# A change to a kernel

A Trainium2 kernel in raw Bass. Each change is traced through the code before it is run; then its result is given, and at the end why.

## The inputs

From the reference program:

~~~python
D_MODEL = 2048
BATCH = 1
SEQ = 128
DEPTH = 2
DEC_BATCH = 1
DEC_SEQ = 128
PAST_LEN = 128
GRID_W = 64
HEAD_DIM = 128
H_A = 6
H_B = 6
KV_B = 2
REP_B = H_B // KV_B
G_C = 4
C_GROUP = 128
W_A = H_A * HEAD_DIM
W_B = H_B * HEAD_DIM
W_C = G_C * C_GROUP
MIX_WIDTH = W_A + W_B + W_C
NA_ROWS = 8
NA_COLS = 16
WIN = 128
BLK = 128
CHUNK = 128
D_FF = -(-8 * D_MODEL // (3 * 256)) * 256
N_MOD = 6
ROPE_BASE = 10000.0
NORM_EPS = 1e-6
ATTN_SCALE = HEAD_DIM ** -0.5
Q_A = 0
K_A = Q_A + W_A
V_A = K_A + W_A
Q_B = V_A + W_A
K_B = Q_B + W_B
V_B = K_B + KV_B * HEAD_DIM
U_C = V_B + KV_B * HEAD_DIM
V_C = U_C + W_C
IN_WIDTH = V_C + W_C
kernel_name = 'hybrid_prefix_diffusion_step'
_drawn_inputs = setup_inputs
def setup_inputs(seed: int = 0) -> dict:
    key = jax.random.key(seed)
    ks = jax.random.split(key, 26)
    def nrm(k, shape, s):
        return jax.random.normal(k, shape, jnp.float32) * s
    D = D_MODEL
    return {
        'x_prompt': nrm(ks[0], (BATCH, SEQ, D), 1.0),
        'x_sample': nrm(ks[1], (DEC_BATCH, DEC_SEQ, D), 1.0),
        'cache_a_k': nrm(ks[2], (DEC_BATCH, DEPTH, H_A, PAST_LEN, HEAD_DIM), 1.0),
        'cache_a_v': nrm(ks[3], (DEC_BATCH, DEPTH, H_A, PAST_LEN, HEAD_DIM), 1.0),
        'cache_b_k': nrm(ks[4], (DEC_BATCH, DEPTH, KV_B, PAST_LEN, HEAD_DIM), 1.0),
        'cache_b_v': nrm(ks[5], (DEC_BATCH, DEPTH, KV_B, PAST_LEN, HEAD_DIM), 1.0),
        'c': nrm(ks[6], (DEC_BATCH, D), 1.0),
        'c_ctx': nrm(ks[7], (D,), 1.0),
        'mod_w': nrm(ks[8], (DEPTH, D, N_MOD * D), 0.5 * D ** -0.5),
        'mod_b': nrm(ks[9], (DEPTH, N_MOD * D), 0.02),
        'norm_mix_pre': 1.0 + nrm(ks[10], (DEPTH, D), 0.05),
        'norm_mix_post': 1.0 + nrm(ks[11], (DEPTH, D), 0.05),
        'norm_ffn_pre': 1.0 + nrm(ks[12], (DEPTH, D), 0.05),
        'norm_ffn_post': 1.0 + nrm(ks[13], (DEPTH, D), 0.05),
        'w_in': nrm(ks[14], (DEPTH, D, IN_WIDTH), D ** -0.5),
        'w_out': nrm(ks[15], (DEPTH, MIX_WIDTH, D), MIX_WIDTH ** -0.5),
        'rpb_a': nrm(ks[16], (DEPTH, H_A, 2 * NA_ROWS - 1, 2 * NA_COLS - 1), 0.3),
        'sink_b': nrm(ks[17], (DEPTH, KV_B, REP_B), 1.0),
        'gmlp_ln_g': 1.0 + nrm(ks[18], (DEPTH, W_C), 0.05),
        'gmlp_ln_b': nrm(ks[19], (DEPTH, W_C), 0.02),
        'gmlp_w': nrm(ks[20], (DEPTH, G_C, CHUNK, CHUNK), CHUNK ** -0.5),
        'gmlp_b': 1.0 + nrm(ks[21], (DEPTH, G_C, CHUNK), 0.1),
        'w_gate': nrm(ks[22], (DEPTH, D, D_FF), D ** -0.5),
        'w_up': nrm(ks[23], (DEPTH, D, D_FF), D ** -0.5),
        'w_down': nrm(ks[24], (DEPTH, D_FF, D), D_FF ** -0.5),
    }
def setup_inputs(seed=0):
    import zlib
    import numpy as np
    out = dict(_drawn_inputs(seed))
    spreads = {}
    factors = {'norm_mix_post': 2.707,
     'norm_ffn_post': 2.92,
     'rpb_a': 5.05,
     'sink_b': 8.0,
     'gmlp_ln_g': 4.256,
     'gmlp_ln_b': 8.0,
     'cache_b_k': 2.89}
    for name, (base, spread) in spreads.items():
        noise = np.random.default_rng([zlib.crc32(name.encode()), seed]).standard_normal(out[name].shape)
        drawn = base * np.exp(spread * noise) if base else spread * noise
        out[name] = __import__('jax').numpy.asarray(drawn.astype(out[name].dtype))
    for name, factor in factors.items():
        out[name] = (out[name] * factor).astype(out[name].dtype)
    return out
~~~

## The kernel

This version passes the check below. Parts that the changes do not touch are left out, as marked.

~~~python
from contextlib import ExitStack
import numpy as np
import concourse.bass as bass
from concourse import mybir
F32 = mybir.dt.float32
F32R = mybir.dt.float32r
ALU = mybir.AluOpType
ACT = mybir.ActivationFunctionType
AX_X = mybir.AxisListType.X
P = 128
D = 2048
KD = D // P
DEPTH = 2
CH = 512
ND = D // CH
# ... lines 16 to 24 left out
NMODC = 6 * D // CH
SCALE = float(P) ** -0.5
# ... lines 27 to 30 left out
UNIT = KD // KB
# ... lines 32 to 48 left out
def edge_of(l, which):
    return 2 * l + which
# ... lines 51 to 77 left out
BANKS = ["A0", "A1", "B0", "B1", "M", "X0", "X1", "T"]
# ... lines 79 to 110 left out
class Plan:
    def __init__(self):
        self.unit, self.mod, self.use = 0, 0, dict.fromkeys(BANKS, 0)
        self.fills, self.fill = dict.fromkeys(BANKS, 0), {}
        self.at = {}
# ... lines 116 to 120 left out
        for l in range(DEPTH):
# ... lines 122 to 126 left out
            self.takes(["B0", "B1"], W_INC // 2 if l else ND * W_INC // 2)
# ... lines 128 to 131 left out
            self.takes(["A0", "A1", "B0", "B1"], ND // 2)
            self.mods(MOD_OUT + 1)
            self.pre(l, 1)
            for g, (_, n) in enumerate(GROUPS):
                self.mark((l, "up", g))
                self.unit += 2 * n
                self.takes(["A0", "A1", "B0", "B1", "X0", "X1"], n)
# ... lines 139 to 142 left out
                self.takes(["A0", "A1", "B0", "B1"], ND // 2)
    def mark(self, key):
        self.at[key] = (self.unit, self.mod, dict(self.use))
# ... lines 146 to 148 left out
    def takes(self, banks, n):
        for b in banks:
            self.use[b] += n
            if b in ("X0", "X1", "T"):
                self.fills[b] += n
    def take(self, bank):
        self.use[bank] += 1
        self.fills[bank] += 1
        self.fill[(bank, self.use[bank] - 1)] = self.fills[bank]
        return bank, self.use[bank] - 1
# ... lines 159 to 188 left out
def build_program(nc, a):
    plan = Plan()
    TOTAL = plan.unit * UNIT
# ... lines 192 to 195 left out
    with ExitStack() as ctx:
        def sem(name):
            return ctx.enter_context(nc.semaphore(name))
        def sb(name, shape, dt=F32, at=ctx):
            return at.enter_context(nc.sbuf_tensor(name, shape, dt))
        bank = {b: ctx.enter_context(nc.psum_tensor(f"bank_{b}", [P, CH], F32)) for b in BANKS}
# ... lines 202 to 206 left out
        x = sb("x", [P, 2, D])
        xt_hi = sb("xt_hi", [P, KD, 2 * P], F32R)
        with ExitStack() as until_mix:
            gate_ffn = sb("gate_ffn", [P, 2, D], F32, until_mix)
        xt_lo = sb("xt_lo", [P, KD, 2 * P], F32R)
        ffn = ExitStack()
        with ExitStack() as until_ffn:
            gate_mix = sb("gate_mix", [P, 2, D], F32, until_ffn)
# ... lines 215 to 217 left out
        f = sb("f", [P, 2, D], F32, ffn)
# ... lines 219 to 222 left out
        gate_at = [gate_mix, gate_ffn]
# ... lines 224 to 247 left out
        ssq = sb("ssq", [P, 2, ND])
# ... lines 249 to 274 left out
        freed = {b: sem(f"freed_{b}") for b in BANKS}
# ... lines 276 to 283 left out
        w_used = sem("w_used")
        half_done = sem("half_done")
# ... lines 286 to 300 left out
        sq_ready = sem("sq_ready")
# ... lines 302 to 336 left out
        def z_complete(engine, l):
            for b in ("A0", "A1", "B0", "B1"):
                engine.wait_ge(freed[b], plan.at[(l, "att")][2][b] + 1)
        def sq_count(l, which):
            return 8 + 16 * edge_of(l, which)
        def last_edge(l, which):
            return edge_of(l, which) == 2 * DEPTH - 1
# ... lines 344 to 349 left out
        def _(sp):
# ... lines 351 to 363 left out
            def piece(u, ph, src):
# ... lines 365 to 368 left out
                if u * UNIT + ph in MOD_FETCH:
                    v, i = MOD_FETCH[u * UNIT + ph]
                    mod_piece(ring_piece(v=v, i=i), v // 6, i % KD, v % 6 * D + i // KD * KB * CH)
            def chunk(u, w, row0, col, pieces=UNIT, ph=0):
                for j in range(pieces):
                    piece(u, ph + j, w[row0 + j * KB * P:row0 + (j + 1) * KB * P, bass.ds(col, CH)])
            def mod_chunk(m, l, js=range(UNIT), col=None):
                for j in js:
# ... lines 377 to 382 left out
                    else:
                        lv, v = divmod(vector_of(m), 6)
                        mod_piece(q, lv, ND * (m % ND) + j // 2, v * D + j % 2 * KB * CH)
# ... lines 386 to 414 left out
            for l in range(DEPTH):
                if l:
                    u, m, _ = plan.at[(l, "win")]
# ... lines 418 to 424 left out
                u, m, _ = plan.at[(l, "out")]
                w = a["w_out"][l]
                first_unit(u, w, 0)
                for step, _, m_att in plan.at[(l, "attention")]:
# ... lines 429 to 436 left out
                first_unit(plan.at[(l, "up", 0)][0], a["w_gate"][l], 0)
                for g, (c0, n) in enumerate(GROUPS):
                    u, _, _ = plan.at[(l, "up", g)]
# ... lines 440 to 444 left out
                    u, m, _ = plan.at[(l, "down", g)]
# ... lines 446 to 451 left out
                if l + 1 < DEPTH:
                    first_unit(plan.at[(l + 1, "win")][0], a["w_in"][l + 1], 0)
            sp.wait_ge(kv_stored, 16 * 4 * DEPTH)
            for s in range(2):
                for n in range(ND):
                    c = slice(n * CH, (n + 1) * CH)
# ... lines 458 to 461 left out
        def _(pool):
            own = [0]
            def link(ins):
                own[0] += 1
                ins.then_inc(pool_own, 1)
                pool.wait_ge(pool_own, own[0])
# ... lines 468 to 493 left out
            def gate_store(l, which):
                i = 2 * l + which
                bk, n = plan.at[(l, "gate_use", which)]
# ... lines 497 to 499 left out
            def gate_load(l, which):
                rows = gate_rows[2 * l + which].rearrange("(s k) c -> s (k c)", s=2)
                for s in range(2):
                    load(gate_at[which][:, s, :], rows[s:s + 1, :].broadcast_to([P, D]), gate_loaded)
            def edge_powers(l, which):
                k = 1 + 4 * edge_of(l, which)
# ... lines 506 to 513 left out
            for l in range(DEPTH):
                pool.wait_ge(xt_ready, xt_count(l, 0))
                pool.wait_ge(w_used, (plan.at[(l, "win")][0] + 4) * UNIT)
# ... lines 517 to 536 left out
                pool.tensor_tensor(turned_b[:], zb, rope[:, 0:1, :].broadcast_to([P, 8, P]), ALU.mult).then_inc(pool_own, 1)
                for i in range(2):
                    for j in range(2):
                        ins = pool.tensor_tensor(c5[:, j::2, i, :], z5[:, j::2, 1 - i, :],
                                                 sn[:, j:j + 1, i, :].broadcast_to([P, 8, 32]), ALU.mult)
                        ins.then_inc(pool_own, 1)
                own[0] += 5
                pool.wait_ge(pool_own, own[0])
                pool.tensor_tensor(turned_b[:], turned_b[:], crossed, ALU.add).then_inc(rope_ready, 1)
# ... lines 546 to 552 left out
                for step, banks, _ in plan.at[(l, "attention")]:
                    if step in (("value", 0), ("value", 1)):
                        for b, i in banks[-2:]:
                            pool.wait_ge(filled[b], plan.fill[(b, i)])
                    elif step == ("turn_c", 0):
                        pool.wait_ge(filled[banks[0][0]], plan.fill[banks[0]])
# ... lines 559 to 561 left out
                pool.wait_ge(w_used, plan.at[(l, "down", 2)][0] * UNIT)
# ... lines 563 to 565 left out
        def _(pe):
# ... lines 567 to 570 left out
            def dense(u, pair, i, hi, lo, nk=KD, ph=0, ready=None, m=None, behind={}, first=0, last=0):
# ... lines 572 to 574 left out
                for js in (range(first), range(first, n - last), range(n - last, n)):
                    together = js.start == first and js.stop == n - last
                    for streams in [(0, 1)] if together else [(0,), (1,)]:
                        for j in js:
# ... lines 579 to 586 left out
                            if streams[-1] == 0:
                                if j == n - 1:
                                    mm.then_inc(half_done, 1)
                                continue
                            mm.then_inc(w_used, 1)
# ... lines 592 to 605 left out
            def products(pair, k, hi, lo, slot, kb, nk=KD, first=0, last=None, streams=(0, 1)):
                for s in streams:
                    t = slice(s * P, (s + 1) * P)
# ... lines 609 to 613 left out
            def start():
# ... lines 615 to 619 left out
                use = plan.at[(0, "win")][2]
                for q in range(ND * QUARTER):
# ... lines 622 to 624 left out
                    pair = "AB"[e % 2]
                    if r % 2 == 0:
                        for s in range(2):
                            free(f"{pair}{s}", use[f"{pair}{s}"] + e // 2)
# ... lines 629 to 633 left out
                    mm.then_inc(w_used, 1)
# ... lines 635 to 684 left out
            def turn_x(l, which, i):
                s, b = turn_order(l, which)[i]
                pe.wait_ge(xn_ready, 8 * edge_of(l, which) + i + 1)
                turn(*plan.at[(l, "pre_uses", which)][i], [f[:, s, (4 * b + t) * P:(4 * b + t + 1) * P] for t in range(4)])
# ... lines 689 to 699 left out
            def gates(l, which):
                pe.wait_ge(gate_ready, 2 * l + which + 1)
                bk, i = plan.at[(l, "gate_use", which)]
# ... lines 703 to 705 left out
            def attention(l):
                got = {}
                for step, banks, m in plan.at[(l, "attention")]:
# ... lines 709 to 790 left out
            for l in range(DEPTH):
                u, m, use = plan.at[(l, "win")]
                def pair(i, ready=None):
                    dense(i * 2 + u, "A", i + use["A0"], xt_hi, xt_lo, ready=ready, m=i + m, behind=IN_FIRST,
                          first=APART if ready else 0)
                    dense(i * 2 + (u + 1), "B", i + use["B0"], xt_hi, xt_lo, m=i + m, behind=IN_SECOND)
                    mod_tail(i + m)
                if l:
                    pair(0, pre(l, 0))
                    for i in range(1, W_INC // 2):
                        pair(i)
                    dense(u + W_INC - 1, "A", use["A0"] + W_INC // 2, xt_hi, xt_lo)
                got = attention(l)
                u, m, use = plan.at[(l, "out")]
                for step, banks in got.items():
                    if step[0] in ("value", "turn_c"):
                        for b, i in banks[-2:]:
                            read(b, i)
                for i in range(ND):
                    at = {q % UNIT: mj for q, mj in OUT_MODS.items() if q // UNIT == i}
                    def burst(k, streams):
                        if k % KB == 0 and k // KB - 1 in at:
                            mi, js = at[k // KB - 1]
                            mod(m + mi, js)
                    dense(i + u, "AB"[i % 2], i // 2 + use["AB"[i % 2] + "0"], xt_hi, xt_lo, ready=burst,
                          last=APART if i == ND - 1 else 0)
                mod(m + MOD_OUT, range(UNIT // 2, UNIT))
                mod_tail(m + MOD_OUT)
                ready = pre(l, 1)
                for g, (c0, n) in enumerate(GROUPS):
                    u, _, use = plan.at[(l, "up", g)]
                    def turn_hidden(i):
                        for s in range(2):
# ... lines 824 to 829 stand in the diff
                        turn_hidden(i)
                    dense(u + 2 * n - 1, "B", use["B0"] + n - 1, xt_hi, xt_lo)
                    def hidden_first(k, streams):
                        if k == KB:
                            turn_hidden(n - 1)
                            if g == 1:
                                gates(l, 1)
                        hidden_ready(k, streams)
                    def hidden_ready(k, streams):
                        if k % 4 == 0:
                            for s in range(2):
                                read(f"X{s}", use[f"X{s}"] + k // 4)
                    u, _, use2 = plan.at[(l, "down", g)]
                    for i in range(ND):
                        p = "AB"[i % 2]
                        dense(u, p, use2[p + "0"] + i // 2, ht_hi, ht_lo, nk=4 * n, ph=2 * n * i,
                              ready=hidden_ready if i else hidden_first,
                              last=APART if g == len(GROUPS) - 1 and i == ND - 1 else 0)
        def ahead(split, u, ph=0, pieces=UNIT, between=None, leave=0, late=None):
            for j in range(pieces - leave):
                split(u, ph + LEAD + j)
                if late:
                    late(j)
                if between and j == pieces - 1 - max(leave, 1):
# ... lines 854 to 857 left out
        def _(act):
            n_sq = [0]
            n_hi = [0]
            def split(u, ph):
# ... lines 862 to 864 left out
                if not (isinstance(u, int) and u * UNIT + ph < RING):
                    act.wait_ge(w_used, u * UNIT + (ph - RING + 1))
                act.copy(whi[:, ph % RING], raw[:, ph % RING]).then_inc(hi_ready, 1)
# ... lines 868 to 871 left out
            def fill_of(b, i):
                act.wait_ge(filled[b], plan.fill.get((b, i), i + 1) if isinstance(i, int) else i + 1)
            def square(src, dst):
                if n_sq[0]:
                    act.wait_ge(sq_ready, n_sq[0])
                n_sq[0] += 1
                act.activation(junk[:], src, ACT.Square, accum_out=dst).then_inc(sq_ready, 1)
            def high(dst, src):
                n_hi[0] += 1
                act.copy(dst, src).then_inc(hi_x, 1)
# ... lines 882 to 886 left out
            def row(i):
                if i:
                    act.wait_ge(filled["T"], i)
                act.copy(mrow[:], bank["M"][:]).then_inc(mrow_ready, 1)
            def pre_scale(l, which, i):
# ... lines 892 to 895 left out
                bk, n = plan.at[(l, "pre_uses", which)][i]
                fill_of(bk, n)
                if b > 1:
                    act.wait_ge(xt_ready, xt_count(l, which) - 8 + order.index((s, b - 2)) + 1)
                for t in range(4):
                    k = 4 * b + t
                    ins = act.activation(xtmp[:, b % 2, s, t, :], bank[bk][:, t * P:(t + 1) * P], ACT.Identity,
                                         scale=scal[:, k, s:s + 1], bias=shift[:, k, s:s + 1])
                ins.then_inc(freed[bk], 1)
            def pre_high(l, which, i):
                s, b = turn_order(l, which)[i]
                bk, n = plan.at[(l, "pre_uses", which)][i]
                act.wait_ge(freed[bk], n + 2)
                high(xt_hi[:, 4 * b:4 * b + 4, s * P:(s + 1) * P], xtmp[:, b % 2, s])
            def pre_pair(l, which, i):
                pre_scale(l, which, i + 1)
                pre_high(l, which, i)
                pre_high(l, which, i + 1)
            def f_square(s, n):
                square(f[:, s, n * CH:(n + 1) * CH], ssq[:, s, n:n + 1])
            def turnover(l, which, u, ph, pieces, use, split, m=None):
                def x_squares(s):
                    for n in range(ND):
# ... lines 919 to 937 stand in the diff
                split(u, ph + pieces + 3)
                l2, w2 = l + which, 1 - which
                act.wait_ge(vec_ready, vec_count(l2, w2))
                pre_scale(l2, w2, 0)
                pre_high(l2, w2, 0)
                x_squares(1)
                pre_high(l2, w2, 1)
                pre_scale(l2, w2, 2)
                pre_high(l2, w2, 2)
                pre_high(l2, w2, 3)
            def pre_late(l, which, j):
                if j < 2:
                    pre_pair(l, which, 4 + 2 * j)
            def start():
                for m in range(2):
                    mod_row(m)
                act.wait_ge(vec_ready, 1)
                pre_pair(0, 0, 0)
                for q in range(ND * QUARTER):
                    n, r = divmod(q, QUARTER)
                    split(0, q + LEAD)
                    if n + 1 < ND and r in (5, 11):
                        mod_row(2 * n + 2 + (r == 11))
# ... lines 961 to 964 left out
            def attention(l):
                z_complete(act, l)
                for step, banks, m in plan.at[(l, "attention")]:
# ... lines 968 to 973 left out
                    elif kind in ("turn", "turn_ck", "turn_ws"):
# ... lines 975 to 977 left out
                        if b == "X0":
                            fill_of(b, i)
                            act.copy(dst[:, 4 * j:4 * j + 4, :], four(bank[b][:])).then_inc(freed[b], 1)
                    elif kind == "score":
# ... lines 982 to 985 left out
                        for (b, i), heads in zip(banks, score_banks(n)):
                            for j, h in enumerate(heads):
                                dst = prob[:, n % 2, h, 0:w]
                                src = dst if n == 2 else bank[b][:, j * w:(j + 1) * w]
                                ins = act.activation(dst, src, ACT.Exp, bias=nmax[:, n, h:h + 1],
                                                     scale=1.0 if n == 2 else SCALE, accum_out=den[:, n, h:h + 1])
                            if n != 2:
                                ins.then_inc(freed[b], 1)
                        if ty:
                            ins = act.activation(esink[:, n, :], esink[:, n, :], ACT.Exp)
                        ins.then_inc(exp_ready, 1) if ty or n == 2 else exp_last(n)
                    elif kind == "value":
                        n = step[1]
                        s, ty = divmod(n, 2)
                        for j, (b, i) in enumerate(banks[:-2]):
                            if b == "X0":
                                fill_of(b, i)
                                k = min(4, NH * (1 + s) - 4 * j)
                                act.copy(pt[:, 4 * j:4 * j + k, :], four(bank[b][:])[:, 0:k, :]).then_inc(freed[b], 1)
# ... lines 1005 to 1016 left out
            act.wait_ge(freed["X0"], 2)
            act.activation(silu_c[:].rearrange("p c t -> p (c t)"), vcols[:, 3 * P:3 * P + 2 * KD],
                           ACT.Silu).then_inc(silu_ready, 1)
            for j in range(LEAD):
                split(0, j)
            act.wait_ge(x_loaded, 32)
            for n in range(ND):
                for s in range(2):
                    square(x[:, s, n * CH:(n + 1) * CH], ssx[:, s, n:n + 1])
            start()
            for l in range(DEPTH):
                u, m, _ = plan.at[(l, "win")]
                if l:
                    ahead(split, u, late=lambda j: pre_late(l, 0, j))
                    ahead(split, u + 1, between=lambda: mod_row(m))
                    for i in range(1, W_INC // 2):
                        ahead(split, i * 2 + u)
                        ahead(split, i * 2 + (u + 1), between=lambda: mod_row(i + m))
                    ahead(split, u + W_INC - 1)
                attention(l)
                u, m, use = plan.at[(l, "out")]
                for i in range(ND):
                    ahead(split, u + i, leave=LEAD if i == ND - 1 else 0)
                    if i == ND - 1:
# ... lines 1041 to 1052 stand in the diff
                        act.wait_ge(w_used, u * UNIT + UNIT)
                        if not (first and g == 0 and l == 0):
                            act.wait_ge(freed["B1"], i + (use["B1"] + 1))
                        for s in range(2):
                            act.activation(sil[:, s, :], bank[f"A{s}"][:], ACT.Silu).then_inc(freed[f"A{s}"], 1)
                    def hidden_high(i):
                        for s in range(2):
                            act.wait_ge(filled[f"X{s}"], i + (use[f"X{s}"] + 1))
                            act.wait_ge(x_loaded, 32)
                            act.copy(ht_hi[:, bass.ds(i * 4, 4), s * P:(s + 1) * P],
                                     four(bank[f"X{s}"][:])).then_inc(ht_hi_ready, 1)
                    ahead(split, u, late=None if g else lambda j: pre_late(l, 1, j))
                    silu(u, 0, True)
                    for i in range(0, n - 1):
                        ahead(split, i * 2 + (u + 1))
                        ahead(split, i * 2 + (u + 2))
                        silu(i * 2 + (u + 2), i + 1)
                        hidden_high(i)
                    ahead(split, u + 2 * n - 1)
                    hidden_high(n - 1)
                    u, _, use2 = plan.at[(l, "down", g)]
                    for i in range(ND):
                        if n == 4:
                            ahead(split, u + i)
                            act.wait_ge(w_used, (u + i + 1) * UNIT)
                        else:
# ... lines 1079 to 1082 left out
                            act.wait_ge(w_used, u * UNIT + 2 * n * (i + 1))
                        for s in range(2):
                            b = f"{'AB'[i % 2]}{s}"
                            if g == 0:
                                act.copy(f[:, s, i * CH:(i + 1) * CH], bank[b][:]).then_inc(freed[b], 1)
                            elif g == 2:
                                act.wait_ge(freed[b], use2[b] + i // 2 + 2)
                                f_square(s, i)
        @block.vector
        def _(dve):
            own = [0]
            n_hi = [0]
            def link(ins):
                own[0] += 1
                ins.then_inc(dve_own, 1)
                dve.wait_ge(dve_own, own[0])
            def split(u, ph):
# ... lines 1100 to 1102 left out
                if not (isinstance(u, int) and u * UNIT + ph < RING):
                    dve.wait_ge(w_used, u * UNIT + (ph - RING + 1))
# ... lines 1105 to 1111 left out
            def accumulate(v, i):
# ... lines 1113 to 1118 left out
                for s in range(2):
                    c = cond[:, 2 * k + s:2 * k + s + 1]
                    if k == 0:
                        ins = dve.tensor_scalar(acc[:, h, s, :], w, c, None, ALU.mult)
                    else:
                        dve.wait_ge(acc_step, dve_op(v, i, s) - 1)
                        ins = dve.scalar_tensor_tensor(out=acc[:, h, s, :], in0=w, scalar=c, in1=acc[:, h, s, :],
                                                       op0=ALU.mult, op1=ALU.add)
                    ins.then_inc(acc_step, 1)
            def fill_of(b, i):
                dve.wait_ge(filled[b], plan.fill.get((b, i), i + 1) if isinstance(i, int) else i + 1)
# ... lines 1130 to 1141 left out
            def mean_square(sums, n_sq, c=slice(0, 2)):
                dve.wait_ge(sq_ready, n_sq)
                link(dve.tensor_reduce(msum[:, c], sums[:, c], AX_X, ALU.add))
                dve.tensor_scalar(ms[:, c], msum[:, c], 1.0 / D, EPS, ALU.mult, ALU.add).then_inc(ms_ready, 1)
# ... lines 1146 to 1149 left out
            def norm_vectors(l, which, ks=slice(0, KD), m=None):
                v = 3 * which
                dve.wait_ge(freed["T"], (m or mod_done(l, v + 1)) + 1)
                link(dve.tensor_tensor(scal[:, ks], mod_t(l, v + 1)[:, ks], mod_b(l, v + 1)[:, ks], ALU.add))
                dve.tensor_tensor(shift[:, ks], mod_t(l, v)[:, ks], mod_b(l, v)[:, ks], ALU.add)
                dve.scalar_tensor_tensor(out=scal[:, ks], in0=scal[:, ks], scalar=1.0, in1=vec(2 * which, l)[:, ks],
                                         op0=ALU.add, op1=ALU.mult).then_inc(vec_ready, 1)
            def normal(l, which, *parts):
                for i in parts:
                    s, n = turn_order(l, which)[i]
                    c = slice(n * CH, (n + 1) * CH)
                    dve.tensor_scalar(f[:, s, c], x[:, s, c], rstd[:, s:s + 1], None, ALU.mult).then_inc(xn_ready, 1)
            def pre_scale(l, which, i):
                if scaled_by_act(l, which, i):
                    return
                order = turn_order(l, which)
                s, b = order[i]
                bk, n = plan.at[(l, "pre_uses", which)][i]
                fill_of(bk, n)
                if b > 1:
                    dve.wait_ge(xt_ready, xt_count(l, which) - 8 + order.index((s, b - 2)) + 1)
                for t in range(4):
                    k = 4 * b + t
                    ins = dve.tensor_scalar(xtmp[:, b % 2, s, t, :], bank[bk][:, t * P:(t + 1) * P], scal[:, k, s:s + 1],
                                            shift[:, k, s:s + 1], ALU.mult, ALU.add)
                ins.then_inc(freed[bk], 1)
            def pre_low(l, which, i):
                s, b = turn_order(l, which)[i]
                t = (slice(None), slice(4 * b, 4 * b + 4), slice(s * P, (s + 1) * P))
                low(xt_lo[t], xtmp[:, b % 2, s], xt_hi[t], xt_ready)
            def turnover(l, which, u, ph, pieces, split, vectors=None):
                now, end = edge_of(l, which), last_edge(l, which)
# ... lines 1182 to 1189 stand in the diff
                        dve.wait_ge(w_used, u * UNIT + ph + pieces)
                    b = f"B{s}"
# ... lines 1192 to 1223 stand in the diff
                dve.wait_ge(rstd_ready, rs + 3)
                add(1)
                pre_low(l2, w2, 0)
                split(u, ph + pieces + 1)
                pre_scale(l2, w2, 1)
                mean_square(ssx, sq + 16, slice(1, 2))
                pre_low(l2, w2, 1)
                dve.wait_ge(rstd_ready, rs + 4)
                normal(l2, w2, 2, 3)
                split(u, ph + pieces + 2)
                pre_scale(l2, w2, 3)
                split(u, ph + pieces + 3)
                pre_low(l2, w2, 2)
                pre_low(l2, w2, 3)
                normal(l2, w2, 4, 5, 6, 7)
            def pre_late(l, which, j):
                if j < 2:
                    pre_pair(l, which, 4 + 2 * j)
            def pre_pair(l, which, i):
                pre_scale(l, which, i)
                pre_low(l, which, i)
                pre_low(l, which, i + 1)
            def start():
                def part(n):
                    norm_vectors(0, 0, slice(4 * n, 4 * n + 4), 2 * (n + 1))
# ... lines 1249 to 1266 left out
            def read_part(n, c, q):
                dve.wait_ge(w_used, q + 1)
                for s in range(2):
                    b = f"{'AB'[(W_INC * n + c) % 2]}{s}"
                    t = z[:, s, c * CH:(c + 1) * CH]
                    if n:
                        dve.tensor_tensor(t, t, bank[b][:], ALU.add).then_inc(freed[b], 1)
                    else:
                        dve.tensor_scalar(t, bank[b][:], 1.0, None, ALU.mult).then_inc(freed[b], 1)
            def read_out(u, col, pair, used=None):
                dve.wait_ge(w_used, used or u * UNIT + UNIT)
                for s in range(2):
                    dve.tensor_scalar(z[:, s, bass.ds(col, CH)], bank[f"{pair}{s}"][:], 1.0, None,
                                      ALU.mult).then_inc(freed[f"{pair}{s}"], 1)
            def gate_vector(l, which):
                v = 3 * which + 2
                dve.wait_ge(freed["T"], mod_done(l, v) + 1)
                by_k = gatev[:].rearrange("p s k -> p k s")
                link(dve.tensor_tensor(by_k, mod_t(l, v), mod_b(l, v), ALU.add))
                dve.tensor_tensor(by_k, by_k, vec(2 * which + 1, l), ALU.mult).then_inc(gate_ready, 1)
            def gates(l, which):
                if l or which:
                    dve.wait_ge(gate_stored, 16 * (2 * l + which))
                bk, i = plan.at[(l, "gate_use", which)]
                fill_of(bk, i)
                dve.tensor_copy(gate_t[:], bank[bk][0:2 * KD, 0:P]).then_inc(freed[bk], 1)
            def gated(l, which, n, s=None, n_sq=None):
                if n == 0:
                    dve.wait_ge(gate_loaded, 16 * 2 * (2 * l + which + 1))
# ... lines 1296 to 1303 stand in the diff
                link(dve.tensor_scalar(nsink[:], sink[:], -1.0, None, ALU.mult))
                for step, banks, m in plan.at[(l, "attention")]:
                    kind = step[0]
                    if kind == "mod_tail":
                        mod_cols(m)
                    elif kind == "gate":
                        gates(l, 0)
                    elif kind in ("turn", "turn_ck", "turn_ws"):
                        b, i = banks[0]
                        dst = {"turn": qkt, "turn_ck": ckt, "turn_ws": wst}[kind]
                        j = step[-1] if kind != "turn_ws" else 0
                        if b == "X1":
                            fill_of(b, i)
                            dve.tensor_copy(dst[:, 4 * j:4 * j + 4, :], four(bank[b][:])).then_inc(freed[b], 1)
                    elif kind == "score":
                        n = step[1]
                        s, ty = divmod(n, 2)
                        w = P * (1 + s)
                        for (b, i), heads in zip(banks, score_banks(n)):
                            fill_of(b, i)
                            k = len(heads)
                            sc = bank[b][:, 0:k * w].rearrange("p (h w) -> p h w", w=w)
                            hs = slice(heads[0], heads[0] + k)
                            if n == 2:
                                dve.scalar_tensor_tensor(out=prob[:, 0, hs, 0:P], in0=sc[:, :, 0:P], scalar=SCALE,
                                                         in1=bias[:, hs, :], op0=ALU.mult, op1=ALU.add)
                                ins = dve.tensor_scalar(prob[:, 0, hs, P:w], sc[:, :, P:w], SCALE, None, ALU.mult)
                                ins.then_inc(freed[b], 1)
                            else:
                                ins = dve.tensor_reduce(rmax[:, n, hs], sc, AX_X, ALU.max)
                        if n == 2:
                            dve.wait_ge(freed[b], i + 2)
                            ins = dve.tensor_reduce(rmax[:, n, :], prob[:, 0, :, :], AX_X, ALU.max)
                        link(ins)
                        if ty:
                            link(dve.scalar_tensor_tensor(out=nmax[:, n, :], in0=rmax[:, n, :], scalar=-SCALE,
                                                          in1=nsink[:], op0=ALU.mult, op1=ALU.min))
                            dve.tensor_tensor(esink[:, n, :], nmax[:, n, :], sink[:], ALU.add).then_inc(nm_ready, 1)
                        else:
                            dve.tensor_scalar(nmax[:, n, :], rmax[:, n, :], -1.0 if n == 2 else -SCALE, None,
                                              ALU.mult).then_inc(nm_ready, 1)
                    elif kind == "soft":
# ... lines 1346 to 1349 left out
                        if ty:
                            link(dve.tensor_tensor(den[:, n, :], den[:, n, :], esink[:, n, :], ALU.add))
                        link(dve.reciprocal(den[:, n, :], den[:, n, :]))
                        pr = prob[:, n % 2, :, 0:w]
                        dve.tensor_tensor(pr, pr, den[:, n, :].unsqueeze(2).broadcast_to([P, NH, w]),
                                          ALU.mult).then_inc(pn_ready, 1)
                    elif kind == "value":
# ... lines 1357 to 1363 left out
                        for (b, i), heads in zip(banks[-2:], (range(0, 4), range(4, 6))):
                            k = len(heads)
                            k0 = ty * NH + heads[0]
                            t = (slice(None), slice(k0, k0 + k), slice(s * P, (s + 1) * P))
                            low(xt_lo[t], four(bank[b][:])[:, 0:k, :], xt_hi[t], freed[b])
                    elif kind == "norm_v":
# ... lines 1370 to 1372 left out
                        link(dve.bn_stats(vstat[:, s, :], v))
                        link(dve.bn_aggr(vmv[:, s, :], vstat[:, s, :]))
                        dve.tensor_scalar(vmv[:, s, 1:2], vmv[:, s, 1:2], EPS, None, ALU.add).then_inc(vmv_ready, 1)
                        dve.wait_ge(vrstd_ready, 2 * l + s + 1)
                        link(dve.tensor_scalar(v, v, vmv[:, s, 0:1], vrstd[:, s:s + 1], ALU.subtract, ALU.mult))
                        link(dve.tensor_tensor(v, v, ln_g[:], ALU.mult))
                        dve.tensor_tensor(v, v, ln_b, ALU.add).then_inc(vn_ready, 1)
                    elif kind == "gate_c":
# ... lines 1381 to 1383 left out
                        for g in range(GC):
                            ug = z[:, s, U_C + g * P:U_C + (g + 1) * P]
                            c = 3 * P + 2 * KD + l * GC + g
                            ins = dve.scalar_tensor_tensor(out=ug, in0=bank[b][:, g * P:(g + 1) * P],
                                                           scalar=vcols[:, c:c + 1], in1=ug, op0=ALU.add, op1=ALU.mult)
                        ins.then_inc(freed[b], 1)
                    elif kind == "turn_c":
                        s = step[1]
                        b, i = banks[0]
                        t = (slice(None), slice(12, 16), slice(s * P, (s + 1) * P))
# ... lines 1394 to 1397 left out
            link(dve.memset(ones_row[:], 0.0))
            for s in range(2):
                ins = dve.memset(ones_row[:, s, s:s + 1], 1.0)
            ins.then_inc(ones_ready, 1)
# ... lines 1402 to 1405 left out
            link(dve.memset(rsel4[:], 0.0))
            dve.wait_ge(const_loaded, 16 * N_CONST)
            for c in range(ND):
                q = slice(32 * c, 32 * c + 32)
                ins = dve.tensor_copy(rsel4[q, 2 * c:2 * c + 2], rsel[q, :])
            ins.then_inc(rsel4_ready, 1)
            dve.wait_ge(silu_ready, 1)
            dve.tensor_copy(cond[:, 0:2 * KD].rearrange("p (t c) -> p t c", c=2),
                            silu_c[:].rearrange("p c t -> p t c")).then_inc(cond_ready, 1)
            for j in range(LEAD):
                split(0, j)
            mean_square(ssx, 8)
            dve.wait_ge(rstd_ready, 1)
            normal(0, 0, 0, 1, 2, 3)
            start()
            for l in range(DEPTH):
                u, m, use = plan.at[(l, "win")]
                def pair(i):
                    ahead(split, i * 2 + u, late=None if i else lambda j: pre_late(l, 0, j))
                    read_out(i * 2 + u, i * 2 * CH, "A")
                    ahead(split, i * 2 + (u + 1))
                    read_out(i * 2 + (u + 1), i * 2 * CH + CH, "B")
                    mod_cols(i + m)
                if l:
                    for i in range(W_INC // 2):
                        pair(i)
                    ahead(split, u + W_INC - 1)
                    read_out(u + W_INC - 1, (W_INC - 1) * CH, "A")
                gate_vector(l, 0)
                attention(l)
                u, m, use = plan.at[(l, "out")]
# ... lines 1437 to 1444 stand in the diff
                    if part:
                        mod_cols(m + MOD_OUT)
                        norm_vectors(l, 1)
                turnover(l, 0, u + ND - 1, 0, UNIT, split, last_mod)
                for g, (c0, n) in enumerate(GROUPS):
                    u, _, use = plan.at[(l, "up", g)]
                    def multiply(u, i):
                        dve.wait_ge(w_used, u * UNIT + UNIT)
                        dve.wait_ge(filled["X1"], i + use["X1"])
                        for s in range(2):
                            dve.wait_ge(freed[f"A{s}"], i + (use[f"A{s}"] + 2))
                            dve.tensor_tensor(hid[:, s, :], sil[:, s, :], bank[f"B{s}"][:],
                                              ALU.mult).then_inc(freed[f"B{s}"], 1)
                    def hidden_low(i, first):
                        for s in range(2):
                            dve.wait_ge(ht_hi_ready, i * 2 + (first + s + 1))
                            t = (slice(None), bass.ds(i * 4, 4), slice(s * P, (s + 1) * P))
                            dve.tensor_tensor(ht_lo[t], four(bank[f"X{s}"][:]), ht_hi[t].bitcast(F32),
                                              ALU.subtract).then_inc(freed[f"X{s}"], 1)
                    first = 2 * (FFC * l + c0)
                    ahead(split, u, late=None if g else lambda j: pre_late(l, 1, j))
                    for i in range(0, n - 1):
                        ahead(split, i * 2 + (u + 1))
# ... lines 1468 to 1477 left out
                    u, _, use2 = plan.at[(l, "down", g)]
                    for i in range(ND):
                        if n == 4:
                            ahead(split, u + i)
                            dve.wait_ge(w_used, (u + i + 1) * UNIT)
                        else:
                            ahead(split, u, 2 * n * i, 2 * n, leave=LEAD if i == ND - 1 else 0)
                            if i:
                                gated(l, 1, i - 1)
# ... lines 1487 to 1491 left out
                            dve.wait_ge(w_used, u * UNIT + 2 * n * (i + 1))
                        for s in range(2):
                            b = f"{'AB'[i % 2]}{s}"
                            if g:
                                c = slice(i * CH, (i + 1) * CH)
                                dve.tensor_tensor(f[:, s, c], f[:, s, c], bank[b][:], ALU.add).then_inc(freed[b], 1)
# ... lines 1498 to 1535 left out
~~~

## The check

Each version is built for the chip and then run in the instruction-level simulator with its race detector on. The run must end, and the outputs must be finite and agree with the reference within bounds. A version can fail by a data race, a semaphore race, a deadlock, NaN or inf, wrong values, a read of memory that it has not written, or a refusal by the build. The simulator fills memory that was never written with NaN and refuses most reads of bytes that still belong to an earlier tile.

## Change 1, to the kernel above

~~~diff
--- before.py
+++ after.py
@@ -824,6 +824,8 @@
                             read(f"B{s}", i + use[f"B{s}"])
                             turn(f"X{s}", i + use[f"X{s}"], [hid[:, s, t * P:(t + 1) * P] for t in range(4)])
                     dense(u, "A", use["A0"], xt_hi, xt_lo, ready=None if g else ready, first=0 if g else APART)
+                    if g == 0:
+                        pe.wait_ge(sq_ready, sq_count(l, 0) + 12)
                     for i in range(0, n - 1):
                         dense(i * 2 + (u + 1), "B", i + use["B0"], xt_hi, xt_lo)
                         dense(i * 2 + (u + 2), "A", i + (use["A0"] + 1), xt_hi, xt_lo)
@@ -919,19 +921,22 @@
                         act.wait_ge(x_new, 8 * edge_of(l, which) + ND * s + n + 1)
                         square(x[:, s, n * CH:(n + 1) * CH], ssx[:, s, n:n + 1])
                 n = ND - 1
-                if which == 0:
-                    act.wait_ge(half_done, edge_of(l, which) + 1)
-                    act.copy(f[:, 0, n * CH:D], bank["B0"][:]).then_inc(freed["B0"], 1)
-                act.wait_ge(freed["B0"], use["B0"] + 3)
-                f_square(0, n)
+                def last_square(s):
+                    if which:
+                        act.wait_ge(freed[f"B{s}"], use[f"B{s}"] + 3)
+                        return f_square(s, n)
+                    if s:
+                        act.wait_ge(w_used, u * UNIT + ph + pieces)
+                    else:
+                        act.wait_ge(half_done, edge_of(l, which) + 1)
+                    square(bank[f"B{s}"][:], ssq[:, s, n:n + 1])
+                last_square(0)
                 if last_edge(l, which):
-                    act.wait_ge(freed["B1"], use["B1"] + 3)
-                    return f_square(1, n)
+                    return last_square(1)
                 split(u, ph + pieces)
                 split(u, ph + pieces + 1)
                 x_squares(0)
-                act.wait_ge(freed["B1"], use["B1"] + 3)
-                f_square(1, n)
+                last_square(1)
                 if m:
                     mod_row(m)
                 split(u, ph + pieces + 2)
@@ -1041,12 +1046,8 @@
                         turnover(l, 0, u + i, 0, UNIT, use, split, m + MOD_OUT)
                         break
                     act.wait_ge(w_used, (u + i + 1) * UNIT)
-                    b = f"{'AB'[i % 2]}0"
-                    act.copy(f[:, 0, i * CH:(i + 1) * CH], bank[b][:]).then_inc(freed[b], 1)
                     for s in range(2):
-                        b = f"{'AB'[i % 2]}{s}"
-                        act.wait_ge(freed[b], use[b] + i // 2 + 2)
-                        f_square(s, i)
+                        square(bank[f"{'AB'[i % 2]}{s}"][:], ssq[:, s, i:i + 1])
                 for g, (c0, n) in enumerate(GROUPS):
                     u, _, use = plan.at[(l, "up", g)]
                     def silu(u, i, first=False):
@@ -1182,8 +1183,6 @@
                 sq, rs = sq_count(l, which), 1 + 4 * now
                 c = slice((ND - 1) * CH, D)
                 def last_chunk(s):
-                    if which == s == 0:
-                        return
                     if s == 0:
                         dve.wait_ge(half_done, now + 1)
                     else:
@@ -1192,32 +1191,35 @@
                     if which:
                         dve.tensor_tensor(f[:, s, c], f[:, s, c], bank[b][:], ALU.add).then_inc(freed[b], 1)
                     else:
-                        dve.tensor_copy(f[:, s, c], bank[b][:]).then_inc(freed[b], 1)
+                        gate_bank(l, ND - 1, s)
+                def last_gate(s, n_sq):
+                    if which:
+                        gated(l, which, ND - 1, s, n_sq)
                 def add(s):
                     for n in range(ND):
                         t = slice(n * CH, (n + 1) * CH)
                         dve.scalar_tensor_tensor(out=x[:, s, t], in0=f[:, s, t], scalar=rstd[:, s:s + 1], in1=x[:, s, t],
                                                  op0=ALU.mult, op1=ALU.add).then_inc(x_new, 1)
                 last_chunk(0)
-                gated(l, which, ND - 1, 0, sq + 7)
                 mean_square(ssq, sq + 7, slice(0, 1))
+                last_gate(0, sq + 7)
                 if vectors:
                     vectors(0)
                 dve.wait_ge(rstd_ready, rs + 1)
                 add(0)
                 last_chunk(1)
                 if end:
-                    gated(l, which, ND - 1, 1, sq + 8)
                     mean_square(ssq, sq + 8, slice(1, 2))
+                    last_gate(1, sq + 8)
                     dve.wait_ge(rstd_ready, rs + 2)
                     return add(1)
                 split(u, ph + pieces)
                 mean_square(ssx, sq + 11, slice(0, 1))
-                gated(l, which, ND - 1, 1, sq + 12)
                 mean_square(ssq, sq + 12, slice(1, 2))
                 l2, w2 = l + which, 1 - which
                 dve.wait_ge(rstd_ready, rs + 2)
                 normal(l2, w2, 0, 1)
+                last_gate(1, sq + 12)
                 if vectors:
                     vectors(1)
                 dve.wait_ge(vec_ready, vec_count(l2, w2))
@@ -1296,8 +1298,16 @@
                 c = slice(n * CH, (n + 1) * CH)
                 for i in range(2) if s is None else [s]:
                     dve.wait_ge(sq_ready, n_sq or sq_count(l, which) + 2 * n + i + 1)
-                    ins = dve.tensor_tensor(f[:, i, c], f[:, i, c], gate_at[which][:, i, c], ALU.mult)
-                link(ins)
+                    if which:
+                        ins = dve.tensor_tensor(f[:, i, c], f[:, i, c], gate_at[which][:, i, c], ALU.mult)
+                    else:
+                        gate_bank(l, n, i)
+                if which:
+                    link(ins)
+            def gate_bank(l, n, s):
+                c = slice(n * CH, (n + 1) * CH)
+                b = f"{'AB'[n % 2]}{s}"
+                dve.tensor_tensor(f[:, s, c], bank[b][:], gate_mix[:, s, c], ALU.mult).then_inc(freed[b], 1)
             def attention(l):
                 dve.wait_ge(att_loaded, 16 * N_ATT * (l + 1))
                 dve.tensor_tensor(bias[:], bias[:], edge[:].unsqueeze(1).broadcast_to([P, NH, P]), ALU.add)
@@ -1437,8 +1447,6 @@
                 for i in range(ND - 1):
                     ahead(split, u + i)
                     dve.wait_ge(w_used, (u + i + 1) * UNIT)
-                    b = f"{'AB'[i % 2]}1"
-                    dve.tensor_copy(f[:, 1, i * CH:(i + 1) * CH], bank[b][:]).then_inc(freed[b], 1)
                     gated(l, 0, i)
                 ahead(split, u + ND - 1, leave=LEAD)
                 def last_mod(part):
~~~

### Trace

1. The diff, hunk by hunk.
- PE, "up" group 0: a new `pe.wait_ge(sq_ready, sq_count(l, 0) + 12)` after the first dense on pair A.
- ACT turnover: `last_square(s)`; for `which == 0` it squares bank B0 or B1 directly into `ssq`, with no copy into `f`.
- ACT "out" loop, chunks 0 to 2: the copy to `f` and its `freed` increment go; both banks are squared directly.
- DVE turnover: `last_chunk` calls `gate_bank`; `last_gate` acts only for `which == 1`, and moves behind `mean_square`, in the second half also behind `normal`.
- DVE `gated` and `gate_bank`: bank times `gate_mix` into `f`, incrementing `freed`; no `link` for `which == 0`.
- DVE "out" loop: the copy of `f[:, 1]` goes.

2. Does each bank still get one `freed` increment per use? For `which == 0`, chunks 0 and 2 use A0/A1, chunks 1 and 3 use B0/B1. Before, ACT incremented for s=0 and DVE for s=1. Now `gate_bank` increments once per (n, s): `gated(l, 0, i)` for i = 0, 1, 2 and `last_chunk(0)`, `last_chunk(1)` for n = 3. That is two per bank, equal to `self.takes(["A0", "A1", "B0", "B1"], ND // 2)`. The removed ACT waits on `freed` guarded reads of `f`, which ACT no longer makes here.

3. Do the square counts still match? Take l=0, which=0: `sq_count` = 8. Chunk 0 gives 9, 10; chunk 1 gives 11, 12; chunk 2 gives 13, 14. `last_square(0)` gives 15 = sq+7, `x_squares(0)` gives 16 to 19 = sq+11, `last_square(1)` gives 20 = sq+12, and `x_squares(1)` ends at 24 = sq+16. DVE waits for sq+7, sq+11, sq+12 and sq+16. At the last edge `last_square(1)` gives sq+8, as waited. Only ACT's squares in the printed lines increment `sq_ready`, each after the previous one, so no wait can be met by a rival increment.

4. Chunks 0 to 2: could PE rewrite a bank under a square? ACT waits `w_used` at (u+i+1)*UNIT, then squares. DVE waits the same `w_used`, then `sq_ready` at sq+2n+s+1, before `gate_bank`. For n=0, s=1 the wait is sq+2, exactly that bank's square. The increment of `freed` therefore follows both readers, and the two engines never read one bank together here. Closed by `dve.wait_ge(sq_ready, n_sq or sq_count(l, which) + 2 * n + i + 1)`.

5. The last chunk differs. `last_chunk(0)` waits `half_done` and calls `gate_bank(l, ND - 1, 0)` without a square wait; `freed["B0"]` may rise while ACT still squares B0. Who writes B0 next? The pair-B dense of up group 0, behind the new wait for sq+12, which covers the B0 square (sq+7) and the B1 square (sq+12). The pre turns also come late: `turn_x` waits `xn_ready`, and `normal(l2, w2, 0, 1)` stands after `mean_square(ssq, sq + 12, ...)`. No write from PE meets either square.

6. Two reads of one bank remain. ACT: `act.wait_ge(half_done, ...)` then `square(bank["B0"])`. DVE: the same wait then `tensor_tensor` from B0. Nothing orders them, and they can run together. B1 has the same shape, though ACT reaches it only after `x_squares(0)`. The PSUM page of the Trainium skill counts ScalarE-read with VectorE-read on one bank and quadrant as a collision on the chip. As memory accesses, two reads have no order to keep: neither changes what the other returns in a model that orders reads against writes. Whether the simulator's detector also models read-read bank collisions is not shown by any printed line. This stays as the open risk.

7. Is `f` visible to `add` now that `gated` has no `link` for `which == 0`? The VectorE page says the drain does not make a same-engine read-after-write safe, so a completed wait is needed. After `gate_bank` on chunk 3, s=0, comes `mean_square(ssq, sq + 7, ...)`, whose `link(dve.tensor_reduce(...))` waits on a later instruction of the strict FIFO queue; earlier chunks are older still. `add(0)` follows. For s=1, two `mean_square` links lie between `last_chunk(1)` and `add(1)`. Closed by those links.

8. Who filled `gate_mix`, and does the earlier dependence create a cycle? `gated(l, 0, 0)` waits `gate_loaded` before the first read, as DVE did at that place before. Bank A0 is now freed only after that wait, but DVE's later splits already stood behind it, so PE was held by the same event. Reads of `gate_mix` end with `last_chunk(1)`, before `add(1)`, whose `x_new` ACT awaits in `x_squares(1)` before it reaches `silu`. A buffer that reuses those bytes is not met early by ACT.

9. Is the write of `f[:, 0]`, moved from ACT to DVE, ordered against older readers? DVE waits `w_used` for the chunk and a `sq_ready` from ACT, so it is behind all that ACT and PE issued before. ACT's later copies into `f` in down group 0 come after `x_squares(1)`, hence after `add(1)`'s reads.

10. `which == 1`: does gating after the sum disturb anything? `mean_square` reads `ssq`, not `f`. `last_gate(0, sq + 7)` follows the square of f chunk 3 and ends in `link` before `add(0)`. `last_gate(1, sq + 12)` now follows `normal(l2, w2, 0, 1)`, which writes `f`. Parts 0 and 1 run before `add(1)` and the second `ssx` mean, so they use the s=0 rstd; `turn_order` is left out, but the printed sequence fits s=0. Chunk 3 of s=1 stays intact.

11. Could the new PE wait deadlock? sq+12 needs `x_squares(0)`, thus `add(0)`, and pair B's last out chunk, all fed by earlier PE work. DVE had to pass sq+12 before `xn_ready`, which the first up dense already needs. The wait is already met when reached.

12. Operand legality: `gate_bank` has one PSUM input and one SBUF input, output in SBUF; the square has an fp32 PSUM input and SBUF outputs. All but the square's `accum_out` are [P, 512]. No buffer grows.

13. Counts, values, visibility and liveness close. The riskiest access is DVE's read of B0 beside ACT's square; the write that could make it a data race is held off by `pe.wait_ge(sq_ready, sq_count(l, 0) + 12)`. The remaining doubt is a read-read bank conflict report. The forecast is a pass, with a PSUM bank conflict as the main alternative.

Verdict before the run: it passes the check (chance of passing: 62 in 100).

### Result

The version failed with a data race.

~~~text
PsumBankConflict: PSUM bank conflict (core 0): Activation READ(bank_B0) and the earlier DVE READ(bank_B0) both use PSUM bank 2, partitions 0-31, and nothing orders them: the earlier instruction is DVE instruction #337 and engine Activation is only synchronized with DVE instructions through #336.
Prior Instruction I-18149 : DVE TensorTensor wait:S[half_done]>=1 out=[dt.float32@f_set+1536:[[4096, 128], [1, 512]]] in=[dt.float32@bank_B0_set:[[512, 128], [1, 512]], dt.float32@gate_mix_set+1536:[[4096, 128], [1, 512]]] op=AluOpType.mult  update:S[freed_B0]++1
Current Instruction I-14928 : ACT Activation wait:S[sq_ready]>=14 out=[dt.float32@junk_set:[[512, 128], [1, 512]], dt.float32@ssq_set+3:[[8, 128], [1, 1]]] in=[dt.float32@bank_B0_set:[[512, 128], [1, 512]], 0, 1, 0] func=ActivationFunctionType.Square  update:S[sq_ready]++1
~~~

## Trying a fix

Step 6 found it: DVE #337 is `gate_bank(l, ND - 1, 0)`, held only by `half_done` >= 1, while ACT's square of `bank_B0` waits for 14 and makes `sq_ready` 15, sq+7. DVE needs that count, and sq+12 for B1, with each read still before a `mean_square` link.

~~~diff
--- before.py
+++ after.py
@@ -1191,6 +1191,4 @@
                     if which:
                         dve.tensor_tensor(f[:, s, c], f[:, s, c], bank[b][:], ALU.add).then_inc(freed[b], 1)
-                    else:
-                        gate_bank(l, ND - 1, s)
                 def last_gate(s, n_sq):
                     if which:
@@ -1202,4 +1200,6 @@
                                                  op0=ALU.mult, op1=ALU.add).then_inc(x_new, 1)
                 last_chunk(0)
+                if not which:
+                    gated(l, which, ND - 1, 0, sq + 7)
                 mean_square(ssq, sq + 7, slice(0, 1))
                 last_gate(0, sq + 7)
@@ -1216,4 +1216,6 @@
                 split(u, ph + pieces)
                 mean_square(ssx, sq + 11, slice(0, 1))
+                if not which:
+                    gated(l, which, ND - 1, 1, sq + 12)
                 mean_square(ssq, sq + 12, slice(1, 2))
                 l2, w2 = l + which, 1 - which
~~~

Each bank of the last chunk is now read by DVE only after ACT's square of it has completed, and each still gets one `freed` increment. The following reduction's link keeps `f` visible to `add`. The sq+12 wait stands where DVE already waited for it, so no new cycle appears. A second fault could remain in left-out uses, such as the buffers that share bytes with `gate_mix`, but the printed order speaks for a pass. Chance of passing: 85 in 100.

The patched version passed the check.

The pass confirms that `sq_ready` waits before both last-chunk reads end the report; no chip run was made. It cures the fault and keeps the direct bank reads. B0's read gives up its overlap with the square, and B1 is freed only after sq+12. The B1 hunk was not tested alone. "Each bank of the last chunk" holds for `which == 0`; for `which == 1` DVE reads first and ACT squares `f`.

## Why change 1 failed

The PSUM page of the Trainium skill states the rule: two engines may not use one bank and quadrant together, reads against reads included. Before the change, for `which == 0`, one engine read each last-chunk bank, ACT B0 and DVE B1, and the squares read `f`. On a chip the result would be at risk where the reads overlap: the page measured `PSUM_COLLISION`, with colliding reads mostly returning wrong data.

The trace in hindsight. Step 6 found the pair and the missing order, cited the rule that reads against reads collide, then set it aside: "two reads have no order to keep". That treated the bank as ordinary memory. Step 13 then ranked a fault already established below a pass. Step 4 had shown what order looks like: the `sq_ready` wait in `gated`, which the last chunk lacked. Step 9 names a `w_used` wait for the moved write of `f[:, 0]`; that holds for chunks 0 to 2, while in the last chunk DVE waited for `half_done`.

Step 7 closed the visibility of `f` by a link on a later DVE instruction, and the run bears that out: the patched version keeps this form, with `mean_square` after each last-chunk gating, and passed. The VectorE page also reports that one intervening DVE op removes the stale read.

To carry over. When a copy out of PSUM is replaced by direct reads from ScalarE and VectorE, check that a wait orders the two engines wherever both touch one bank and quadrant, the last chunk included. Reads of one bank and quadrant by two engines conflict unless something orders them, and a common wait on the producer does not.
